# A change to a kernel

A Trainium2 kernel in Tile for eight cores. Each change is traced through the code before it is run; then its result is given, and at the end why.

## The inputs

From the reference program:

~~~python
D_MODEL = 1024
BATCH = 1
SEQ = 1024
DEPTH = 1
N_ATT_HEADS = 4
ATT_DK = 64
ATT_DV = 2 * ATT_DK
ATT_QK_W = N_ATT_HEADS * 2 * ATT_DK
ATT_V_W = N_ATT_HEADS * ATT_DV
Q_BLOCK = 128
CHUNK = 128
SGU_GROUPS = 4
SGU_GROUP_DIM = 128
SGU_W = SGU_GROUPS * SGU_GROUP_DIM
IN_W = 2 * ATT_QK_W + ATT_V_W + 2 * SGU_W
BRANCH_W = ATT_V_W + SGU_W
N_EXPERTS = 16
CAP_FACTOR = 2
D_FF_EXPERT = 2048
EPS = 1e-6
kernel_name = "hybrid_diffattn_sgu_ec_moe_encoder"
_drawn_inputs = setup_float32
def setup_float32(seed: int = 0) -> dict:
    key = jax.random.key(0)
    ks = jax.random.split(key, 24)
    f32 = jnp.float32
    L, D = DEPTH, D_MODEL
    nrm = lambda k, shape, scale: jax.random.normal(k, shape, f32) * scale
    return {
        "x": jax.random.normal(ks[0], (BATCH, SEQ, D), f32),
        "norm_mix_g": 1.0 + nrm(ks[1], (L, D), 0.02),
        "w_in": nrm(ks[2], (L, D, IN_W), D ** -0.5),
        "w_gate": nrm(ks[3], (L, D, 2 * D), D ** -0.5),
        "b_gate": nrm(ks[4], (L, 2 * D), 0.02),
        "lam_q1": nrm(ks[5], (L, ATT_DK), 0.1),
        "lam_k1": nrm(ks[6], (L, ATT_DK), 0.1),
        "lam_q2": nrm(ks[7], (L, ATT_DK), 0.1),
        "lam_k2": nrm(ks[8], (L, ATT_DK), 0.1),
        "subln_g": 1.0 + nrm(ks[9], (L, ATT_DV), 0.02),
        "sgu_ln_g": 1.0 + nrm(ks[10], (L, SGU_W), 0.02),
        "sgu_ln_b": nrm(ks[11], (L, SGU_W), 0.02),
        "sgu_w": nrm(ks[12], (L, SGU_GROUPS, CHUNK, CHUNK), CHUNK ** -0.5),
        "sgu_b": 1.0 + nrm(ks[13], (L, SGU_GROUPS, CHUNK), 0.02),
        "w_branch": nrm(ks[14], (L, BRANCH_W, D), (BRANCH_W // 2) ** -0.5),
        "w_out": nrm(ks[15], (L, D, D), D ** -0.5),
        "norm_ffn_g": 1.0 + nrm(ks[16], (L, D), 0.02),
        "w_router": nrm(ks[17], (L, D, N_EXPERTS), D ** -0.5),
        "w_e_gate": nrm(ks[18], (L, N_EXPERTS, D, D_FF_EXPERT), D ** -0.5),
        "w_e_up": nrm(ks[19], (L, N_EXPERTS, D, D_FF_EXPERT), D ** -0.5),
        "w_e_down": nrm(ks[20], (L, N_EXPERTS, D_FF_EXPERT, D), D_FF_EXPERT ** -0.5),
        "final_norm_g": 1.0 + nrm(ks[21], (D,), 0.02),
    }
def setup_float32(seed=0):
    import zlib
    import numpy as np
    out = dict(_drawn_inputs(seed))
    spreads = {}
    factors = {'b_gate': 8.0,
     'lam_q1': 8.0,
     'lam_k2': 3.091,
     'subln_g': 5.011,
     'sgu_ln_g': 6.726,
     'sgu_ln_b': 7.367,
     'sgu_b': 7.644,
     'norm_ffn_g': 4.49,
     'final_norm_g': 2.749}
    for name, (base, spread) in spreads.items():
        noise = np.random.default_rng([zlib.crc32(name.encode()), seed]).standard_normal(out[name].shape)
        drawn = base * np.exp(spread * noise) if base else spread * noise
        out[name] = __import__('jax').numpy.asarray(drawn.astype(out[name].dtype))
    for name, factor in factors.items():
        out[name] = (out[name] * factor).astype(out[name].dtype)
    return out
def setup_inputs():
    return {k: jnp.asarray(v).astype(jnp.bfloat16) for k, v in setup_float32(0).items()}
~~~

## The kernel

This version passes the check below.

~~~python
import numpy as np
import concourse.bass as bass
import concourse.tile as tile
from concourse import mybir
from concourse import libnrt
BF = mybir.dt.bfloat16
F16 = mybir.dt.float16
F32 = mybir.dt.float32
I32 = mybir.dt.int32
ACT = mybir.ActivationFunctionType
ALU = mybir.AluOpType
AX = mybir.AxisListType
G8 = [list(range(8))]
EPS = 1e-6
ALL = ("core_a", "core_b", "hbm")
def input_shard_spec():
    return {
        "x": (None, ALL, None),
        "w_e_gate": (None, ALL, None, None),
        "w_e_up": (None, ALL, None, None),
        "w_e_down": (None, ALL, None, None),
        "final_norm_g": (ALL,),
    }
def core_tables():
    pos = np.arange(1024, dtype=np.float32)
    r = np.arange(128, dtype=np.float32)
    aug = np.zeros((8, 3, 5, 1024), np.float16)
    bd = np.zeros((8, 128, 128), np.float16)
    for c in range(8):
        s = 2.0 ** (-2.0 * (c // 2 + 1))
        aug[c, 1, 0:2], aug[c, 2, 0:2] = -s * pos, 1.0
        aug[c, 0, 2:5] = 1.0
        aug[c, 1, 2], aug[c, 2, 2] = 1.0, s * pos
        aug[c, 1, 3], aug[c, 2, 3] = -1.0, -s * pos
        bd[c] = -s * np.abs(r[:, None] - r[None, :])
    return aug, bd
def sync_dep(tc, later, earlier):
    tc.add_manual_dep(
        later.ins, earlier.ins.name,
        mybir.DependencyInfo(mybir.DependencyClass.Sync, mybir.DependencyReason.DATA),
        reason="pace",
    )
def kernel(tc, ins, outs):
    nc = tc.nc
    out = outs[0]
    V, S, P, T = nc.vector, nc.scalar, nc.gpsimd, nc.tensor
    aug_np, bd_np = core_tables()
    augd = nc.inline_tensor(aug_np, name="augtab")
    bdd = nc.inline_tensor(bd_np, name="bdtab")
    cst = np.zeros((128, 256), np.float16)
    cst[:, 0:128] = np.eye(128)
    cst[:, 128:256] = np.arange(128)[None, :]
    cstd = nc.inline_tensor(cst, name="csttab")
    colt = np.zeros((128, 8, 2), np.float16)
    colt[:, :, 0] = np.arange(128)[:, None]
    colt[:, :, 1] = 128 * np.arange(8)[None, :]
    coltd = nc.inline_tensor(colt, name="colttab")
    kixd = nc.inline_tensor((1023 - np.arange(1024, dtype=np.int32)).reshape(8, 128, 1), name="kixtab")
    selt = np.zeros((6, 2, 128), np.float16)
    selt[0:3, 0], selt[3:6, 1] = 1.0, 1.0
    seld = nc.inline_tensor(selt, name="seltab")
    RING = 22
    ctx = []
    def pool(**kw):
        p = tc.tile_pool(**kw)
        ctx.append(p)
        return p.__enter__()
    cp = pool(name="const", bufs=1)
    wp = pool(name="wring", bufs=RING)
    sp = pool(name="scratch", bufs=1)
    ps_cm = tc.tile_pool(name="psum", bufs=1, space=bass.MemoryType.PSUM)
    psum = [ps_cm.__enter__()]
    def bank(shape, dt=F32, name="bk", tag="sm"):
        n = {"sm": 1, "av": 1, "s2": 2, "s1": 2, "big": 2}[tag]
        return psum[0].tile(shape, dt, name=name, tag=tag, bufs=n)
    rot = ["sm", "av", "s2", "s2"]
    rotc = [0]
    def sm(shape, dt=F32, name="smt", tag=None):
        if tag is None:
            tag = rot[rotc[0] % len(rot)]
            rotc[0] += 1
        return bank(shape, dt, name, tag)
    def big(shape, dt=F32, name="bigt"):
        return bank(shape, dt, name, "big")
    loads = []
    hold = {}
    def wload(src, shape):
        t = wp.tile([128, 2048], BF, name="wchunk", tag="w")
        a, b = shape
        v = t[:].rearrange("p (a b) -> p a b", a=a)
        i = nc.sync.dma_start(out=v, in_=src)
        lag = 2 if len(loads) < 8 else 3
        if len(loads) >= lag:
            sync_dep(tc, i, loads[-lag])
        if len(loads) in hold:
            sync_dep(tc, i, hold[len(loads)])
        loads.append(i)
        return v
    ms = tc.manual_schedule()
    ms.__enter__()
    S.preload_act_table_set("natural_log_exp_and_others")
    xt = cp.tile([128, 1024], BF, name="xt")
    nc.sync.dma_start(out=xt[:], in_=ins["x"][0])
    cf = cp.tile([128, 256], F16, name="cf")
    S.dma_start(out=cf[:], in_=cstd[:, 0:256])
    vec = cp.tile([8, 128], BF, name="vec")
    S.dma_start(out=vec[:], in_=ins["norm_mix_g"].rearrange("o (k p) -> (o k) p", p=128))
    vecb = cp.tile([25, 128], BF, name="vecb")
    wz = cp.tile([128, 512], BF, name="wz")
    V.memset(wz[:], 0.0)
    epsc = cp.tile([128, 1], F32, name="epsc")
    V.memset(epsc[:], EPS)
    pid = nc.gpsimd.partition_id()
    id16 = cf[:, 0:128]
    iota128 = cf[:, 128:256]
    win = ins["w_in"][0]
    def colchunk(w, c0):
        return wload(w[:, c0:c0 + 256].rearrange("(k p) f -> p k f", p=128), (8, 256))
    wq = [colchunk(win, 256 * i) for i in range(4)]
    dp_cm = tc.tile_pool(name="dense", bufs=1)
    dp = dp_cm.__enter__()
    aug = dp.tile([128, 5, 1024], F16, name="aug")
    V.memset(aug[64:128, :, :], 0.0)
    vaug = dp.tile([128, 8, 132], F16, name="vaug")
    V.memset(vaug[:, :, 128:132], 1.0)
    qa1, qa2, kL, kR, kD = (aug[:, i, :] for i in range(5))
    bdiag = dp.tile([128, 128], F16, name="bdiag")
    P.dma_start(out=aug[64:67, :, :], in_=augd[bass.ds(pid, 1)].rearrange("o r v f -> (o r) v f"))
    P.dma_start(out=bdiag[:], in_=bdd[bass.ds(pid, 1)].rearrange("o p f -> (o p) f"))
    def late_loads():
        lamv = dp.tile([128, 4, 64], BF, name="lamv")
        for i, n in enumerate(["lam_q1", "lam_k1", "lam_q2", "lam_k2"]):
            nc.sync.dma_start(out=lamv[:, i, :], in_=ins[n][0, :].partition_broadcast(128))
        wr = cp.tile([128, 8, 16], BF, name="wr")
        nc.sync.dma_start(out=wr[:], in_=ins["w_router"][0].rearrange("(k p) e -> p k e", p=128))
        sel = cp.tile([6, 2, 128], F16, name="sel")
        nc.sync.dma_start(out=sel[:], in_=seld[:, :, :])
        colb0 = cp.tile([128, 8, 2], F16, name="colb0")
        nc.sync.dma_start(out=colb0[:], in_=coltd[:, :, :])
        return lamv, wr, sel, colb0
    wus = [colchunk(win, 1536 + 256 * i) for i in range(4)]
    wq += [colchunk(win, 1024 + 256 * i) for i in range(2)]
    slg = dp.tile([128, 512], BF, name="slg")
    slb = dp.tile([128, 512], BF, name="slb")
    sbb = dp.tile([128, 512], BF, name="sbb")
    sw = dp.tile([128, 4, 128], BF, name="sw")
    nc.sync.dma_start(out=slg[:], in_=ins["sgu_ln_g"][0, :].partition_broadcast(128))
    nc.sync.dma_start(out=slb[:], in_=ins["sgu_ln_b"][0, :].partition_broadcast(128))
    nc.sync.dma_start(out=sw[:], in_=ins["sgu_w"][0].rearrange("g t s -> t g s"))
    nc.sync.dma_start(out=sbb[:], in_=ins["sgu_b"][0].rearrange("g t -> (g t)").partition_broadcast(128))
    P.dma_start(out=vecb[0:16, :], in_=ins["b_gate"].rearrange("o (k p) -> (o k) p", p=128))
    P.dma_start(out=vecb[16:24, :], in_=ins["norm_ffn_g"].rearrange("o (k p) -> (o k) p", p=128))
    kix = cp.tile([128, 1], I32, name="kix")
    P.dma_start(out=kix[:], in_=kixd[bass.ds(pid, 1)].rearrange("o p f -> (o p) f"))
    P.dma_start(out=vecb[24:25, :], in_=ins["subln_g"][:, :])
    wg = [colchunk(ins["w_gate"][0], 256 * i) for i in range(8)]
    lamv, wr, sel, colb0 = late_loads()
    wb = [colchunk(ins["w_branch"][0], 256 * i) for i in range(4)]
    wo = []
    for h in range(2):
        for c in range(2):
            wo.append(wload(ins["w_out"][0][512 * c:512 * c + 512, 512 * h:512 * h + 512].rearrange("(k p) f -> p k f", p=128), (4, 512)))
    iota1k = cp.tile([128, 1024], F16, name="iota1k")
    gfb = cp.tile([128, 1024], BF, name="gfb")
    nc.sync.dma_start(out=gfb[:], in_=ins["norm_ffn_g"][0, :].partition_broadcast(128))
    glb = cp.tile([128, 128], BF, name="glb")
    nc.sync.dma_start(out=glb[:], in_=ins["final_norm_g"][:].partition_broadcast(128))
    def expert_loads(e):
        g, u, d = [], [], []
        for j in range(8):
            g.append(colchunk(ins["w_e_gate"][0, e], 256 * j))
            u.append(colchunk(ins["w_e_up"][0, e], 256 * j))
        for h in range(2):
            for j in range(4):
                d.append(wload(ins["w_e_down"][0, e][512 * j:512 * j + 512, 512 * h:512 * h + 512].rearrange("(k p) f -> p k f", p=128), (4, 512)))
        return g, u, d
    idb = cp.tile([128, 128], BF, name="idb")
    V.tensor_copy(idb[:], id16)
    idf = cp.tile([128, 128], F32, name="idf")
    V.tensor_copy(idf[:], id16)
    junk = cp.tile([128, 1024], F32, name="junk")
    ss = cp.tile([128, 1], F32, name="ss")
    S.activation(junk[:], xt[:], ACT.Square, accum_out=ss[:])
    rstd = cp.tile([128, 1], F32, name="rstd")
    def rsqrt_act(dst, src, n):
        S.activation(dst, src, ACT.Ln, bias=epsc[:], scale=1.0 / n)
        S.activation(dst, dst, ACT.Exp, scale=-0.5)
    rsqrt_act(rstd[:], ss[:], 1024.0)
    def rsqrt(dst, src, n):
        m = list(dst.shape)
        y, xh, t = (sp.tile(m, F32, name="rq%d" % i, tag="rq%d" % i, bufs=2) for i in range(3))
        V.tensor_scalar(xh[:], src, 1.0 / n, EPS, ALU.mult, ALU.add)
        V.tensor_scalar(y[:].bitcast(I32), xh[:].bitcast(I32), 1, None, ALU.arith_shift_right)
        V.tensor_scalar(y[:].bitcast(I32), y[:].bitcast(I32), -1, 0x5F3759DF, ALU.mult, ALU.add)
        V.tensor_scalar(xh[:], xh[:], -0.5, None, ALU.mult)
        for it in range(2):
            if m[1] == 1:
                V.scalar_tensor_tensor(t[:], y[:], xh[:], y[:], ALU.mult, ALU.mult)
            else:
                V.tensor_tensor(t[:], y[:], y[:], ALU.mult)
                V.tensor_tensor(t[:], t[:], xh[:], ALU.mult)
            V.scalar_tensor_tensor(dst if it == 1 else y[:], t[:], 1.5, y[:], ALU.add, ALU.mult)
    def warm(n, tag="s1"):
        wt = bank([128, 512], F32, "wt", tag)
        for _ in range(n):
            T.matmul(wt[:], wz[:, 0:128], wz[:], start=True, stop=True)
    warm(7)
    vcol = cp.tile([128, 33], F32, name="vcol")
    vps = sm([128, 8], BF, name="vps", tag="av")
    T.transpose(vps[:], vec[:], idb[0:8, 0:8])
    V.tensor_copy(vcol[:, 0:8], vps[:])
    hT = dp.tile([128, 8, 128], F16, name="hT")
    for h in range(2):
        xps = sm([128, 4, 128], BF, name="xps", tag="s2")
        for k in range(4):
            T.transpose(xps[:, k, :], xt[:, 512 * h + 128 * k:512 * h + 128 * k + 128], idb[:])
        V.tensor_tensor(hT[:, 4 * h:4 * h + 4, :], xps[:], vcol[:, 4 * h:4 * h + 4].unsqueeze(2).broadcast_to([128, 4, 128]), ALU.mult)
    RB = dp.tile([128, 128], F32, name="RB")
    def projT(w2, tag=None):
        pt = sm([128, 4, 128], name="projT", tag=tag)
        for c in range(4):
            for k in range(8):
                T.matmul(pt[:, c, :], w2[c // 2][:, k, 128 * (c % 2):128 * (c % 2) + 128], hT[:, k, :], start=k == 0, stop=k == 7)
        return pt
    def projN_half(pt, w2, c):
        for k in range(8):
            T.matmul(pt[:, 256 * c:256 * c + 256], hT[:, k, :], w2[c][:, k, :], start=k == 0, stop=k == 7)
    def projN(w2):
        pt = sm([128, 512], name="projN")
        for c in range(2):
            projN_half(pt, w2, c)
        return pt
    qs = dp.tile([64, 8, 128], F16, name="qs")
    ks = dp.tile([64, 8, 128], F16, name="ks")
    vs = dp.tile([128, 8, 128], F16, name="vs")
    pq = projT(wq[0:2], "sm")
    rbp = bank([128, 128], F32, "rbp", "s1")
    T.matmul(rbp[:], rstd[:].broadcast_to([128, 128]), idf[:], start=True, stop=True)
    S.activation(RB[:], rbp[:], ACT.Copy)
    pk = projT(wq[2:4], "av")
    for dst, pt, sc in ((qs, pq, 0.125), (ks, pk, 1.0)):
        for c in range(2):
            rb = RB[64 * c:64 * c + 64, :].unsqueeze(1).broadcast_to([64, 4, 128])
            V.scalar_tensor_tensor(dst[:, c::2, :], pt[64 * c:64 * c + 64], sc, rb, ALU.mult, ALU.mult)
    with tc.collective(replica_groups=G8, shared_outs=[qa1[0:64, :], kL[0:64, :]], sems=1) as cc:
        (r,) = cc.sems
        n = cc.remote_dma_broadcast_einops(qa1[0:64, :].rearrange("p (r f) -> p r f", r=8), qs[:], remote_sem=r, rearrange="R p S f -> S p R f")
        n += cc.remote_dma_broadcast_einops(kL[0:64, :].rearrange("p (r f) -> p r f", r=8), ks[:], remote_sem=r, rearrange="R p S f -> S p R f")
        cc.wait_inc(r, n, acquire=[qa1[0:64, :], kL[0:64, :]])
    pu = projT(wus[0:2])
    uT = dp.tile([128, 512], F32, name="uT")
    uz = dp.tile([128, 4, 128], F32, name="uz")
    V.tensor_tensor(uz[:], pu[:], RB[:].unsqueeze(1).broadcast_to([128, 4, 128]), ALU.mult)
    S.activation(uT[:], uz[:].rearrange("p c t -> p (c t)"), ACT.Gelu)
    pss = sm([128, 512], name="projN")
    projN_half(pss, wus[2:4], 0)
    sguT = dp.tile([128, 4, 128], F16, name="sguT")
    def v_stage():
        pv = projN(wq[4:6])
        S.activation(vs[:, 0::2, :], pv[:].rearrange("p (h f) -> p h f", h=4), ACT.Copy, scale=rstd[:])
        V.tensor_copy(vs[:, 1::2, :], vs[:, 0::2, :])
        with tc.collective(replica_groups=G8, shared_outs=[vaug[:, :, 0:128]], sems=1) as cc:
            (r,) = cc.sems
            n = cc.remote_dma_broadcast_einops(vaug[:, :, 0:128], vs[:], remote_sem=r, rearrange="R p S f -> S p R f")
            cc.wait_inc(r, n, acquire=[vaug[:, :, 0:128]])
    snt = dp.tile([128, 512], F16, name="sn")
    swT = dp.tile([128, 4, 128], BF, name="swT")
    st6 = dp.tile([128, 6], F32, name="st6")
    mv = dp.tile([128, 2], F32, name="mv")
    srs = dp.tile([128, 1], F32, name="srs")
    def sgu_a():
        V.bn_stats(st6[:], sg[:])
        V.bn_aggr(mv[:], st6[:])
        yield
        y, xh, t = (dp.tile([128, 1], F32, name="sq%d" % i) for i in range(3))
        V.tensor_scalar(xh[:], mv[:, 1:2], EPS, None, ALU.add)
        V.tensor_scalar(y[:].bitcast(I32), xh[:].bitcast(I32), 1, None, ALU.arith_shift_right)
        yield
        V.tensor_scalar(y[:].bitcast(I32), y[:].bitcast(I32), -1, 0x5F3759DF, ALU.mult, ALU.add)
        V.tensor_scalar(xh[:], xh[:], -0.5, None, ALU.mult)
        yield
        for it in range(2):
            V.scalar_tensor_tensor(t[:], y[:], xh[:], y[:], ALU.mult, ALU.mult)
            yield
            V.scalar_tensor_tensor(srs[:] if it else y[:], t[:], 1.5, y[:], ALU.add, ALU.mult)
            yield
        V.tensor_scalar(sg[:], sg[:], mv[:, 0:1], srs[:], ALU.subtract, ALU.mult)
        yield
        V.tensor_tensor(sg[:], sg[:], slg[:], ALU.mult)
        yield
        V.tensor_tensor(snt[:], sg[:], slb[:], ALU.add)
        while True:
            yield
    def sgu_b():
        swp = sm([128, 4, 128], BF, name="swp", tag="sm")
        for g in range(4):
            T.transpose(swp[:, g, :], sw[:, g, :], idb[:])
        S.activation(swT[:], swp[:], ACT.Copy)
    def sgu_c():
        zps = sm([128, 4, 128], name="zps", tag="sm")
        for g in range(4):
            T.matmul(zps[:, g, :], snt[:, 128 * g:128 * g + 128], swT[:, g, :], start=True, stop=True)
        zb = dp.tile([128, 512], F32, name="zb")
        V.tensor_tensor(zb[:], zps[:].rearrange("p g t -> p (g t)"), sbb[:], ALU.add)
        V.tensor_tensor(sguT[:].rearrange("p g t -> p (g t)"), zb[:], uT[:], ALU.mult)
    tg = dp.tile([128, 16, 128], F32, name="tg")
    def gate_pe(gi, tag="sm", pg=None):
        if pg is None:
            pg = projT(wg[2 * gi:2 * gi + 2], tag=tag)
        gz = dp.tile([128, 4, 128], F32, name="gz", tag="gz", bufs=2)
        V.tensor_tensor(gz[:], pg[:], RB[:].unsqueeze(1).broadcast_to([128, 4, 128]), ALU.mult)
        return gi, gz
    def gate_act(gp, cs=range(4)):
        gi, gz = gp
        for c in cs:
            m = 4 * gi + c
            S.activation(tg[:, m, :], gz[:, c, :], ACT.Tanh, bias=bgh[:, m:m + 1], scale=0.5)
    V.tensor_copy(qa2[0:64, :], qa1[0:64, :])
    V.tensor_copy(kD[0:64, :], kL[0:64, :])
    V.tensor_copy(kR[0:64, :], kL[0:64, :])
    oall = dp.tile([128, 8, 128], F16, name="oall")
    negm = dp.tile([128, 8], F16, name="negm")
    rden = dp.tile([128, 8], F32, name="rden")
    s1t, s2t, pTt = {}, {}, {}
    def att_a(j):
        s1 = s1t[j] = bank([128, 1024], F32, "s1", "s1")
        a, b = 128 * j, 128 * j + 128
        for c0 in (0, 512):
            lo, hi = c0, min(c0 + 512, a)
            if lo < hi:
                T.matmul(s1[:, lo:hi], qa1[:, a:b], kL[:, lo:hi], start=True, stop=True)
            lo, hi = max(c0, b), c0 + 512
            if lo < hi:
                T.matmul(s1[:, lo:hi], qa1[:, a:b], kR[:, lo:hi], start=True, stop=True)
            if c0 <= a < c0 + 512:
                T.matmul(s1[:, a:b], qa1[:, a:b], kD[:, a:b], start=True, stop=False)
                T.matmul(s1[:, a:b], id16, bdiag[:], start=False, stop=True)
        V.tensor_reduce(negm[:, j:j + 1], s1[:], axis=AX.X, op=ALU.max, negate=True)
    def att_m(j):
        s2t[j] = sm([128, 4, 128], name="s2", tag="s2")
        mr = s2t[j][64:65, 0, :]
        T.matmul(mr, negm[:, j:j + 1], id16, start=True, stop=True)
        S.activation(qa2[64:65, 128 * j:128 * j + 128], mr, ACT.Copy)
    def att_b(j):
        a, b = 128 * j, 128 * j + 128
        pT = pTt[j] = dp.tile([128, 8, 128], F16, name="pT", tag="pT", bufs=4)
        for h in range(2):
            s2 = s2t[j] if h == 0 else sm([128, 4, 128], name="s2", tag="s2")
            for kt in range(4 * h, 4 * h + 4):
                kk = slice(128 * kt, 128 * kt + 128)
                kv = kL if kt < j else (kR if kt > j else kD)
                T.matmul(s2[:, kt % 4, :], kv[:, kk], qa2[:, a:b], start=True, stop=kt != j)
                if kt == j:
                    T.matmul(s2[:, kt % 4, :], id16, bdiag[:], start=False, stop=True)
            S.activation(pT[:, 4 * h:4 * h + 4, :], s2[:], ACT.Exp)
    def att_c(j, tag="av"):
        av = sm([128, 132], name="avt", tag=tag)
        for kt in range(8):
            T.matmul(av[:, 0:129], pTt[j][:, kt, :], vaug[:, kt, 0:129], start=kt == 0, stop=kt == 7)
        V.reciprocal(rden[:, j:j + 1], av[:, 128:129])
        V.tensor_scalar(oall[:, j, :], av[:, 0:128], rden[:, j:j + 1], None, ALU.mult)
    bgh = cp.tile([128, 16], F32, name="bgh")
    subg = cp.tile([128, 1], F32, name="subg")
    def vecb_cols():
        vpb = sm([128, 26], BF, name="vpb", tag="sm")
        T.transpose(vpb[:, 0:25], vecb[:], idb[0:25, 0:25])
        V.tensor_copy(vcol[:, 8:33], vpb[:, 0:25])
        V.tensor_scalar(bgh[:], vcol[:, 8:24], 0.5, None, ALU.mult)
        V.tensor_scalar(subg[:], vcol[:, 32:33], 1.0 - 0.2, None, ALU.mult)
    nlam = dp.tile([128, 1], F32, name="nlam")
    wrf = cp.tile([128, 8, 16], F32, name="wrf")
    gq = []
    def lam_a():
        lj = dp.tile([128, 2, 64], F32, name="lj")
        V.tensor_tensor(lj[:], lamv[:, 0::2, :], lamv[:, 1::2, :], ALU.mult)
        l2 = dp.tile([128, 2], F32, name="l2")
        V.tensor_reduce(l2[:], lj[:], axis=AX.X, op=ALU.add)
        le = dp.tile([128, 2], F32, name="le")
        S.activation(le[:], l2[:], ACT.Exp)
        return le
    def gate_fill(gi):
        g = gate_pe(gi)
        gq.extend([(g, (0, 1)), (g, (2, 3))])
    fill = {1: [sgu_b], 2: [vecb_cols], 3: [lambda: gate_fill(0)], 6: [sgu_c]}
    LAG = 3
    sgen = sgu_a()
    att_a(0)
    projN_half(pss, wus[2:4], 1)
    sg = dp.tile([128, 512], F32, name="sg")
    S.activation(sg[:], pss[:], ACT.Gelu, scale=rstd[:])
    S.preload_act_table_set("exp_and_others")
    next(sgen)
    att_a(1)
    next(sgen)
    cq = {3: [0], 4: [1, 2], 5: [3], 6: [4], 7: [5, 6, 7]}
    for j in range(8):
        att_m(j)
        if j < 6:
            att_a(j + 2)
            next(sgen)
        att_b(j)
        if j == 0:
            v_stage()
        if gq:
            gate_act(*gq.pop(0))
        for c in cq.get(j, []):
            att_c(c, "sm" if c == 6 else "av")
            next(sgen)
        for f in fill.get(j, []):
            f()
    le = lam_a()
    V.scalar_tensor_tensor(nlam[:], le[:, 1:2], -0.2, le[:, 0:1], ALU.add, ALU.subtract)
    V.tensor_tensor(wrf[:], wr[:], vcol[:, 24:32].unsqueeze(2).broadcast_to([128, 8, 16]), ALU.mult)
    orecv = dp.tile([128, 8, 128], F16, name="orecv")
    with tc.collective(replica_groups=G8, shared_outs=[orecv[:]], sems=1) as cc:
        (r,) = cc.sems
        n = cc.remote_dma_broadcast_einops(orecv[:], oall[:], remote_sem=r, rearrange="R p S f -> S p R f")
        cc.wait_inc(r, n, acquire=[orecv[:]])
    gate_act(gate_pe(1, "s2"))
    gate_act(gate_pe(2, "s2"))
    pg3 = projT(wg[6:8], tag="s2")
    msg = dp.tile([128, 8, 128], F32, name="msg")
    pysg = []
    for h in range(2):
        py = sm([128, 4, 128], name="py", tag=("sm", "av")[h])
        for c in range(4):
            w = wb[2 * h + c // 2]
            for k in range(4):
                T.matmul(py[:, c, :], w[:, 4 + k, 128 * (c % 2):128 * (c % 2) + 128], sguT[:, k, :], start=k == 0, stop=k == 3)
        pysg.append(py)
    at = dp.tile([128, 4, 128], F32, name="at")
    V.scalar_tensor_tensor(at[:], orecv[:, 1::2, :], nlam[:], orecv[:, 0::2, :], ALU.mult, ALU.add)
    ass = dp.tile([128, 4], F32, name="ass")
    asj = dp.tile([128, 2, 128], F32, name="asj")
    for h in range(4):
        V.scalar_tensor_tensor(asj[:, 1, :], at[:, h, :], 1.0, at[:, h, :], ALU.mult, ALU.mult, accum_out=ass[:, h:h + 1])
    rsqrt(ass[:], ass[:], 128.0)
    at16 = dp.tile([128, 4, 128], F16, name="at16")
    V.tensor_tensor(at16[:], at[:], ass[:].unsqueeze(2).broadcast_to([128, 4, 128]), ALU.mult)
    gate_act(gate_pe(3, pg=pg3))
    atp = sm([128, 4, 128], F16, name="atp", tag="s2")
    for h in range(4):
        T.transpose(atp[:, h, :], at16[:, h, :], id16)
    attT = dp.tile([128, 4, 128], F16, name="attT")
    V.tensor_scalar(attT[:], atp[:], subg[:], None, ALU.mult)
    for h in range(2):
        V.scalar_tensor_tensor(msg[:, 4 * h:4 * h + 4, :], tg[:, 8 + 4 * h:12 + 4 * h, :], 1.0, pysg[h][:], ALU.add, ALU.mult)
    mixT = dp.tile([128, 8, 128], F16, name="mixT")
    pys = []
    for h in range(2):
        py = sm([128, 4, 128], name="py", tag="s2")
        for c in range(4):
            w = wb[2 * h + c // 2]
            for k in range(4):
                T.matmul(py[:, c, :], w[:, k, 128 * (c % 2):128 * (c % 2) + 128], attT[:, k, :], start=k == 0, stop=k == 3)
        ya = dp.tile([128, 4, 128], F32, name="ya", tag="ya", bufs=2)
        V.scalar_tensor_tensor(ya[:], tg[:, 4 * h:4 * h + 4, :], 1.0, py[:], ALU.add, ALU.mult)
        V.tensor_tensor(mixT[:, 4 * h:4 * h + 4, :], ya[:], msg[:, 4 * h:4 * h + 4, :], ALU.add)
    x2 = cp.tile([128, 1024], F32, name="x2")
    ssq = dp.tile([128, 2], F32, name="ssq")
    x2T = dp.tile([128, 8, 128], F32, name="x2T")
    x2g = dp.tile([128, 1024], F32, name="x2g")
    h2b = cp.tile([128, 1024], BF, name="h2b")
    pos = [sm([128, 512], name="po", tag="s2"), sm([128, 512], name="po", tag="sm")]
    for kk in range(2):
        for h in range(2):
            for k in range(4 * kk, 4 * kk + 4):
                T.matmul(pos[h][:], mixT[:, k, :], wo[2 * h + kk][:, k % 4, :], start=k == 0, stop=k == 7)
    for h in range(2):
        hs = slice(512 * h, 512 * h + 512)
        V.scalar_tensor_tensor(x2[:, hs], pos[h][:], 0.5, xt[:, hs], ALU.mult, ALU.add)
        P.tensor_tensor(x2g[:, hs], x2[:, hs], gfb[:, hs], ALU.mult)
    lp = sm([128, 16], name="lp", tag="av")
    for h in range(2):
        hs = slice(512 * h, 512 * h + 512)
        S.activation(junk[:, hs], x2[:, hs], ACT.Square, accum_out=ssq[:, h:h + 1])
        xp = sm([128, 4, 128], name="xp", tag="s2")
        for k in range(4):
            T.transpose(xp[:, k, :], x2[:, 512 * h + 128 * k:512 * h + 128 * k + 128], idf[:])
        if h == 0:
            S.activation(x2T[:, 0:4, :], xp[:], ACT.Copy)
        else:
            V.tensor_copy(x2T[:, 4:8, :], xp[:])
    for k in range(8):
        T.matmul(lp[:], x2T[:, k, :], wrf[:, k, :], start=k == 0, stop=k == 7)
    warm(6)
    rs2 = cp.tile([128, 1], F32, name="rs2")
    V.tensor_tensor(rs2[:], ssq[:, 0:1], ssq[:, 1:2], ALU.add)
    rsqrt(rs2[:], rs2[:], 1024.0)
    nmx = dp.tile([128, 1], F32, name="nmx")
    V.tensor_reduce(nmx[:], lp[:], axis=AX.X, op=ALU.max, negate=True)
    V.tensor_tensor(nmx[:], nmx[:], rs2[:], ALU.mult)
    ex = dp.tile([128, 16], F32, name="ex")
    exs = dp.tile([128, 1], F32, name="exs")
    S.activation(ex[:], lp[:], ACT.Exp, bias=nmx[:], scale=rs2[:], accum_out=exs[:])
    rex = dp.tile([128, 1], F32, name="rex")
    V.reciprocal(rex[:], exs[:])
    aff = cp.tile([128, 16, 2], F32, name="aff")
    V.tensor_scalar(aff[:, :, 0], ex[:], rex[:], 1e-30, ALU.mult, ALU.max)
    ai = aff[:].bitcast(I32)
    V.scalar_tensor_tensor(ai[:, :, 1], ai[:, :, 0], -1024, kix[:].broadcast_to([128, 16]), ALU.bitwise_and, ALU.bitwise_or)
    pcs = dp.tile([128, 16, 3], BF, name="pcs")
    res = dp.tile([128, 16], F32, name="res")
    V.tensor_copy(pcs[:, :, 0], aff[:, :, 1])
    V.tensor_tensor(res[:], aff[:, :, 1], pcs[:, :, 0], ALU.subtract)
    V.tensor_copy(pcs[:, :, 1], res[:])
    V.tensor_tensor(pcs[:, :, 2], res[:], pcs[:, :, 1], ALU.subtract)
    apT = sm([48, 128], BF, name="apT", tag="sm")
    T.transpose(apT[:], pcs[:].rearrange("p e f -> p (e f)"), idb[:])
    warm(4)
    affT = cp.tile([48, 128], BF, name="affT")
    hold[37] = V.tensor_copy(affT[:], apT[:])
    S.activation(h2b[:], x2g[:], ACT.Copy, scale=rs2[:])
    affc = cp.tile([128, 8, 2, 2], F32, name="affc")
    affr = cp.tile([6, 8, 128], BF, name="affr")
    dp_cm.__exit__(None, None, None)
    ps_cm.__exit__(None, None, None)
    ps2_cm = tc.tile_pool(name="psum2", bufs=1, space=bass.MemoryType.PSUM, reuse_waits="tile")
    psum[0] = ps2_cm.__enter__()
    fp_cm = tc.tile_pool(name="ffn", bufs=1, reuse_waits="tile")
    fp = fp_cm.__enter__()
    h2all = fp.tile([128, 2, 8, 512], BF, name="h2all", tag="hx")
    x2r = fp.tile([128, 8, 128], F32, name="x2r")
    with tc.collective(replica_groups=G8, shared_outs=[affc[:], affr[:], h2all[:], x2r[:]], sems=4) as cc:
        r0, r1, r2, r3 = cc.sems
        n0 = cc.remote_dma_broadcast_einops(affr[:], affT[:], remote_sem=r0, rearrange="R (S e) t -> S e R t")
        n0 += cc.remote_dma_broadcast_einops(affc[:], aff[:].rearrange("p (s e) f -> p s e f", s=8), remote_sem=r0, rearrange="R p S e f -> S p R e f")
        n1 = cc.remote_dma_broadcast_einops(h2all[:, 0], h2b[:, 0:512], remote_sem=r1, repeat="R p f -> S p R f")
        n3 = cc.remote_dma_broadcast_einops(h2all[:, 1], h2b[:, 512:1024], remote_sem=r3, repeat="R p f -> S p R f")
        n2 = cc.remote_dma_broadcast_einops(x2r[:], x2[:].rearrange("p (s f) -> p s f", s=8), remote_sem=r2, rearrange="R p S f -> S p R f")
        cc.wait_inc(r0, n0, acquire=[affc[:], affr[:]])
        cc.wait_inc(r1, n1, acquire=[h2all[:, 0]])
        cc.wait_inc(r3, n3, acquire=[h2all[:, 1]])
        cc.wait_inc(r2, n2, acquire=[x2r[:]])
    for j in range(8):
        P.tensor_scalar(iota1k[:, 128 * j:128 * j + 128], iota128, float(128 * j), None, ALU.add)
    idx = cp.tile([128, 2], F32, name="idx")
    gval = cp.tile([128, 2], F32, name="gval")
    NA = 4
    st = {}
    def rank_pe(e):
        for bn in ("bp", "bd"):
          bp = st[e, bn] = big([128, 1024], name=bn)
          for h in range(2):
            T.matmul(bp[:, 512 * h:512 * h + 512], sel[:, e, :], affr[:].rearrange("p r t -> p (r t)")[:, 512 * h:512 * h + 512], start=True, stop=True)
    def rank_act(e):
        bp = st[e, "bp"]
        ca = st[e, "ca"] = fp.tile([128, NA + 1], F32, name="ca", tag="ca", bufs=2)
        cj = fp.tile([128, 1024], BF, name="cj", tag="cj")
        for j in range(NA):
            S.activation(cj[:], bp[:], ACT.Sign, bias=affc[:, j, e, 1:2], scale=-1.0, accum_out=ca[:, j:j + 1])
        S.activation(cj[:, 0:512], bp[:, 0:512], ACT.Sign, bias=affc[:, NA, e, 1:2], scale=-1.0, accum_out=ca[:, NA:NA + 1])
    def rank_cnt(e):
        bp, ca = st[e, "bd"], st[e, "ca"]
        cd = fp.tile([128, 8 - NA], F32, name="cd", tag="cd", bufs=2)
        dj = fp.tile([128, 1024], BF, name="dj", tag="dj")
        for j in range(NA, 8):
            c = 512 if j == NA else 0
            V.tensor_scalar(dj[:, c:], bp[:, c:], affc[:, j, e, 1:2], 0.0, ALU.is_gt, ALU.add, accum_out=cd[:, j - NA:j - NA + 1])
        rk = fp.tile([128, 8], F32, name="rk", tag="rk", bufs=2)
        V.tensor_scalar(rk[:, 0:NA], ca[:, 0:NA], -0.5, 511.5, ALU.mult, ALU.add)
        V.tensor_copy(rk[:, NA + 1:], cd[:, 1:])
        V.tensor_scalar(rk[:, NA:NA + 1], ca[:, NA:NA + 1], -0.5, 256.0, ALU.mult, ALU.add)
        V.tensor_tensor(rk[:, NA:NA + 1], rk[:, NA:NA + 1], cd[:, 0:1], ALU.add)
        Pm = st[e, "Pm"] = fp.tile([128, 8, 128], BF, name="Pm", tag="Pm", bufs=2)
        for j in range(8):
            V.tensor_scalar(Pm[:, j, :], iota128, rk[:, j:j + 1], None, ALU.is_equal)
    def cols(e):
        ce = st[e, "ce"] = fp.tile([128, 8, 4], BF, name="ce", tag="ce", bufs=2)
        P.tensor_copy(ce[:, :, 2:4], colb0[:])
        P.tensor_copy(ce[:, :, 0], affc[:, :, e, 0])
        alo = fp.tile([128, 8], F32, name="alo", tag="alo", bufs=2)
        P.tensor_tensor(alo[:], affc[:, :, e, 0], ce[:, :, 0], ALU.subtract)
        P.tensor_copy(ce[:, :, 1], alo[:])
    def gather(e):
        Pm, ce = st[e, "Pm"], st[e, "ce"]
        xsT = st[e, "xsT"] = fp.tile([128, 8, 128], BF, name="xsT", tag="xsT", bufs=2)
        for h in range(2):
            gp = sm([128, 4, 128], name="gp")
            for d in range(4):
                for j in range(8):
                    T.matmul(gp[:, d, :], h2all[:, h, j, 128 * d:128 * d + 128], Pm[:, j, :], start=j == 0, stop=j == 7)
            V.tensor_copy(xsT[:, 4 * h:4 * h + 4, :], gp[:])
        ip = sm([128, 4], name="ip")
        for j in range(8):
            T.matmul(ip[:], Pm[:, j, :], ce[:, j, :], start=j == 0, stop=j == 7)
        ips = fp.tile([128, 4], F32, name="ips", tag="ips", bufs=2)
        V.tensor_copy(ips[:], ip[:])
        V.tensor_tensor(gval[:, e:e + 1], ips[:, 0:1], ips[:, 1:2], ALU.add)
        V.tensor_tensor(idx[:, e:e + 1], ips[:, 2:3], ips[:, 3:4], ALU.add)
    W = {e: expert_loads(e) for e in range(2)}
    idxa = cp.tile([128, 8, 2], F32, name="idxa")
    xs = fp.tile([128, 520], F32, name="xs")
    def gateup(e, f4):
        wge, wue, _ = W[e]
        if f4 == 0:
            st[e, "hid"] = fp.tile([128, 16, 128], BF, name="hid", tag="hid", bufs=2)
        pa = sm([128, 4, 128], name="pa")
        pb = sm([128, 4, 128], name="pb")
        for dst, w in ((pa, wge), (pb, wue)):
            for c in range(4):
                wc = w[2 * f4 + c // 2]
                for k in range(8):
                    T.matmul(dst[:, c, :], wc[:, k, 128 * (c % 2):128 * (c % 2) + 128], st[e, "xsT"][:, k, :], start=k == 0, stop=k == 7)
        sa = fp.tile([128, 4, 128], F32, name="sa", tag="sa", bufs=2)
        S.activation(sa[:], pa[:], ACT.Silu)
        V.tensor_tensor(st[e, "hid"][:, 4 * f4:4 * f4 + 4, :], sa[:], pb[:], ALU.mult)
    def down(e):
        wde = W[e][2]
        ysb = fp.tile([128, 8, 128], BF, name="ysb", tag="ysb", bufs=2)
        for h in range(2):
            pd = sm([128, 512], name="pd")
            for f in range(16):
                T.matmul(pd[:], st[e, "hid"][:, f, :], wde[4 * h + f // 4][:, f % 4, :], start=f == 0, stop=f == 15)
            S.activation(ysb[:, 4 * h:4 * h + 4, :].rearrange("p a b -> p (a b)"), pd[:], ACT.Copy, scale=gval[:, e:e + 1])
        yr = st[e, "yr"] = fp.tile([128, 8, 128], BF, name="yr", tag="yr", bufs=2)
        with tc.collective(replica_groups=G8, shared_outs=[yr[:]], sems=1) as cc:
            (r,) = cc.sems
            n = cc.remote_dma_broadcast_einops(yr[:], ysb[:], remote_sem=r, rearrange="R p S f -> S p R f")
            cc.wait_inc(r, n, acquire=[yr[:]])
    def onehot(e, rng):
        if (e, "PT") not in st:
            st[e, "PT"] = fp.tile([128, 8, 1024], BF, name="PT", tag="PT")
        for rr in rng:
            V.tensor_scalar(st[e, "PT"][:, rr, :], iota1k[:], idxa[:, rr, e:e + 1], None, ALU.is_equal)
    def combine(e):
        comb = big([128, 8, 128], name="comb")
        for i in range(8):
            for rr in range(8):
                T.matmul(comb[:, i, :], st[e, "PT"][:, rr, 128 * i:128 * i + 128], st[e, "yr"][:, rr, :], start=rr == 0, stop=rr == 7)
        V.tensor_tensor(x2r[:], comb[:], x2r[:], ALU.add)
    cols(0)
    cols(1)
    rank_pe(0)
    rank_act(0)
    warm(8, "sm")
    warm(8, "s2")
    rank_cnt(0)
    rank_pe(1)
    rank_act(1)
    gather(0)
    gateup(0, 0)
    rank_cnt(1)
    gateup(0, 1)
    gateup(0, 2)
    gather(1)
    with tc.collective(replica_groups=G8, shared_outs=[idxa[:]], sems=1) as cc:
        (r,) = cc.sems
        n = cc.remote_dma_broadcast_einops(idxa[:], idx[:], remote_sem=r, repeat="R p f -> S p R f")
        cc.wait_inc(r, n, acquire=[idxa[:]])
    for f4 in range(3, 4):
        gateup(0, f4)
        onehot(0, range(0, 4))
        if f4 > 1:
            onehot(0, range(4 * f4 - 8, 4 * f4 - 4))
    down(0)
    gateup(1, 0)
    gateup(1, 1)
    pieces = [(0, 1, 0), (1, 1, 65), (2, 2, 130), (4, 2, 260), (6, 2, 390)]
    x3 = fp.tile([128, 4160], F32, name="x3", tag="hx")
    x3p = [x3[:, 8 * o:8 * (o + 65 * ni)].rearrange("p (r f) -> p r f", r=8) for _, ni, o in pieces]
    P.memset(x3[:], 0.0)
    combine(0)
    gateup(1, 2)
    onehot(1, range(0, 4))
    gateup(1, 3)
    onehot(1, range(4, 8))
    down(1)
    warm(11, "av")
    S.preload_act_table_set("natural_log_exp_and_others")
    x3f = fp.tile([128, 8, 128], F32, name="x3f")
    sqj = fp.tile([128, 128], F32, name="sqj")
    for p, (i0, ni, o) in enumerate(pieces):
        cb = sm([128, 2, 128], name="cb", tag="s2")
        for i in range(ni):
            for rr in range(8):
                q = 128 * (i0 + i)
                T.matmul(cb[:, i, :], st[1, "PT"][:, rr, q:q + 128], st[1, "yr"][:, rr, :], start=rr == 0, stop=rr == 7)
        pp = slice(i0, i0 + ni)
        V.tensor_tensor(x3f[:, pp, :], cb[:, 0:ni], x2r[:, pp, :], ALU.add)
        for i in range(ni):
            S.activation(sqj[:], x3f[:, i0 + i, :], ACT.Square, accum_out=xs[:, o + 64 * ni + i:o + 64 * ni + i + 1])
        V.tensor_tensor(xs[:, o:o + 64 * ni].bitcast(BF).rearrange("p (i f) -> p i f", i=ni), x3f[:, pp, :], glb[:].unsqueeze(1).broadcast_to([128, ni, 128]), ALU.mult)
    NP = len(pieces)
    with tc.collective(replica_groups=G8, shared_outs=[x3[:]], sems=NP) as cc:
        for arm in tc.SwitchCoreId([mybir.EngineType.Pool], n=128):
            me = arm.logical % 8
            base = arm.logical - me
            root = libnrt.logical_to_physical_core_id(base)
            to = libnrt.PhysicalAddress.from_phys(root)
            mask = libnrt.get_dma_mask_from_physical(arm.pa.phys, root)
            for p, (i0, ni, o) in enumerate(pieces):
                cc.remote_dma(x3p[p][:, me, :], xs[:, o:o + 65 * ni], remote_sem=cc.sems[p], pid=to.pnc, routing_id=to.rid, dma_engine_mask=mask)
            if me == 0:
                tot = sum(bin(libnrt.get_dma_mask_from_physical(libnrt.logical_to_physical_core_id(base + r), root)).count("1") for r in range(8))
                for p in range(NP):
                    cc.wait_inc(cc.sems[p], tot, acquire=[x3p[p]])
    fss = fp.tile([128, 8], F32, name="fss")
    for p, (i0, ni, o) in enumerate(pieces):
        pp = slice(i0, i0 + ni)
        V.tensor_reduce(fss[:, pp], x3p[p][:, :, 64 * ni:65 * ni].rearrange("p r i -> p i r"), axis=AX.X, op=ALU.add)
        rsqrt_act(fss[:, pp], fss[:, pp], 1024.0)
        oi = fp.tile([128, 2, 1024], BF, name="oi", tag="oi", bufs=3)
        for i in range(ni):
            V.tensor_scalar(oi[:, i, :].rearrange("p (r f) -> p r f", r=8), x3p[p][:, :, 64 * i:64 * i + 64].bitcast(BF), fss[:, i0 + i:i0 + i + 1], None, ALU.mult)
        nc.sync.dma_start(out=out[0, 128 * i0:128 * (i0 + ni), :].rearrange("(i p) d -> p i d", p=128), in_=oi[:, 0:ni])
    ms.__exit__(None, None, None)
    fp_cm.__exit__(None, None, None)
    ps2_cm.__exit__(None, None, None)
    for p in reversed(ctx):
        p.__exit__(None, None, None)
~~~

## The check

Each version is built for the chip and then run in the instruction-level simulator with its race detector on. The run must end, and the outputs must be finite and agree with the reference within bounds. A version can fail by a data race, a semaphore race, a deadlock, NaN or inf, wrong values, a read of memory that it has not written, or a refusal by the build. The simulator fills memory that was never written with NaN and refuses most reads of bytes that still belong to an earlier tile. Tile gives a tile its slot at its first write; tiles of one tag take their slots in the order in which the code first writes them, while other ready work may be reordered; a deadlock over slots is found when the kernel is built.

## Change 1, to the kernel above

~~~diff
--- before.py
+++ after.py
@@ -216,7 +216,7 @@
             T.transpose(xps[:, k, :], xt[:, 512 * h + 128 * k:512 * h + 128 * k + 128], idb[:])
         V.tensor_tensor(hT[:, 4 * h:4 * h + 4, :], xps[:], vcol[:, 4 * h:4 * h + 4].unsqueeze(2).broadcast_to([128, 4, 128]), ALU.mult)
     RB = dp.tile([128, 128], F32, name="RB")
-    def projT(w2, tag=None):
+    def projT(w2, tag=None, hT=hT):
         pt = sm([128, 4, 128], name="projT", tag=tag)
         for c in range(4):
             for k in range(8):
@@ -304,17 +304,17 @@
         V.tensor_tensor(zb[:], zps[:].rearrange("p g t -> p (g t)"), sbb[:], ALU.add)
         V.tensor_tensor(sguT[:].rearrange("p g t -> p (g t)"), zb[:], uT[:], ALU.mult)
     tg = dp.tile([128, 16, 128], F32, name="tg")
-    def gate_pe(gi, tag="sm", pg=None):
-        if pg is None:
-            pg = projT(wg[2 * gi:2 * gi + 2], tag=tag)
-        gz = dp.tile([128, 4, 128], F32, name="gz", tag="gz", bufs=2)
-        V.tensor_tensor(gz[:], pg[:], RB[:].unsqueeze(1).broadcast_to([128, 4, 128]), ALU.mult)
-        return gi, gz
+    hTn = dp.tile([128, 8, 128], F16, name="hTn")
+    def norm_h(h):
+        hs = slice(4 * h, 4 * h + 4)
+        V.tensor_tensor(hTn[:, hs, :], hT[:, hs, :], RB[:].unsqueeze(1).broadcast_to([128, 4, 128]), ALU.mult)
+    def gate_pe(gi, tag="sm"):
+        return gi, projT(wg[2 * gi:2 * gi + 2], tag=tag, hT=hTn)
     def gate_act(gp, cs=range(4)):
-        gi, gz = gp
+        gi, pg = gp
         for c in cs:
             m = 4 * gi + c
-            S.activation(tg[:, m, :], gz[:, c, :], ACT.Tanh, bias=bgh[:, m:m + 1], scale=0.5)
+            S.activation(tg[:, m, :], pg[:, c, :], ACT.Tanh, bias=bgh[:, m:m + 1], scale=0.5)
     V.tensor_copy(qa2[0:64, :], qa1[0:64, :])
     V.tensor_copy(kD[0:64, :], kL[0:64, :])
     V.tensor_copy(kR[0:64, :], kL[0:64, :])
@@ -337,15 +337,18 @@
                 T.matmul(s1[:, a:b], id16, bdiag[:], start=False, stop=True)
         V.tensor_reduce(negm[:, j:j + 1], s1[:], axis=AX.X, op=ALU.max, negate=True)
     def att_m(j):
-        s2t[j] = sm([128, 4, 128], name="s2", tag="s2")
-        mr = s2t[j][64:65, 0, :]
+        if j < 6:
+            s2t[j] = sm([128, 4, 128], name="s2", tag="s2")
+            mr = s2t[j][64:65, 0, :]
+        else:
+            mr = bank([128, 128], F32, "mr", "s1")[64:65, :]
         T.matmul(mr, negm[:, j:j + 1], id16, start=True, stop=True)
         S.activation(qa2[64:65, 128 * j:128 * j + 128], mr, ACT.Copy)
     def att_b(j):
         a, b = 128 * j, 128 * j + 128
         pT = pTt[j] = dp.tile([128, 8, 128], F16, name="pT", tag="pT", bufs=4)
         for h in range(2):
-            s2 = s2t[j] if h == 0 else sm([128, 4, 128], name="s2", tag="s2")
+            s2 = s2t[j] if h == 0 and j < 6 else sm([128, 4, 128], name="s2", tag="s2")
             for kt in range(4 * h, 4 * h + 4):
                 kk = slice(128 * kt, 128 * kt + 128)
                 kv = kL if kt < j else (kR if kt > j else kD)
@@ -358,7 +361,7 @@
         for kt in range(8):
             T.matmul(av[:, 0:129], pTt[j][:, kt, :], vaug[:, kt, 0:129], start=kt == 0, stop=kt == 7)
         V.reciprocal(rden[:, j:j + 1], av[:, 128:129])
-        V.tensor_scalar(oall[:, j, :], av[:, 0:128], rden[:, j:j + 1], None, ALU.mult)
+        return V.tensor_scalar(oall[:, j, :], av[:, 0:128], rden[:, j:j + 1], None, ALU.mult)
     bgh = cp.tile([128, 16], F32, name="bgh")
     subg = cp.tile([128, 1], F32, name="subg")
     def vecb_cols():
@@ -381,7 +384,7 @@
     def gate_fill(gi):
         g = gate_pe(gi)
         gq.extend([(g, (0, 1)), (g, (2, 3))])
-    fill = {1: [sgu_b], 2: [vecb_cols], 3: [lambda: gate_fill(0)], 6: [sgu_c]}
+    fill = {1: [sgu_b, lambda: norm_h(0)], 2: [vecb_cols, lambda: norm_h(1)], 3: [lambda: gate_fill(0)], 6: [sgu_c]}
     LAG = 3
     sgen = sgu_a()
     att_a(0)
@@ -394,7 +397,10 @@
     next(sgen)
     cq = {3: [0], 4: [1, 2], 5: [3], 6: [4], 7: [5, 6, 7]}
     for j in range(8):
-        att_m(j)
+        if j < 7:
+            att_m(j)
+        if j == 6:
+            att_m(7)
         if j < 6:
             att_a(j + 2)
             next(sgen)
@@ -404,10 +410,11 @@
         if gq:
             gate_act(*gq.pop(0))
         for c in cq.get(j, []):
-            att_c(c, "sm" if c == 6 else "av")
+            olast = att_c(c, "sm" if c in (2, 6) else "av")
             next(sgen)
         for f in fill.get(j, []):
             f()
+    sync_dep(tc, loads[24], olast)
     le = lam_a()
     V.scalar_tensor_tensor(nlam[:], le[:, 1:2], -0.2, le[:, 0:1], ALU.add, ALU.subtract)
     V.tensor_tensor(wrf[:], wr[:], vcol[:, 24:32].unsqueeze(2).broadcast_to([128, 8, 16]), ALU.mult)
@@ -418,7 +425,8 @@
         cc.wait_inc(r, n, acquire=[orecv[:]])
     gate_act(gate_pe(1, "s2"))
     gate_act(gate_pe(2, "s2"))
-    pg3 = projT(wg[6:8], tag="s2")
+    gate_act(gate_pe(3, "s2"))
+    S.preload_act_table_set("natural_log_exp_and_others")
     msg = dp.tile([128, 8, 128], F32, name="msg")
     pysg = []
     for h in range(2):
@@ -437,14 +445,13 @@
     rsqrt(ass[:], ass[:], 128.0)
     at16 = dp.tile([128, 4, 128], F16, name="at16")
     V.tensor_tensor(at16[:], at[:], ass[:].unsqueeze(2).broadcast_to([128, 4, 128]), ALU.mult)
-    gate_act(gate_pe(3, pg=pg3))
+    for h in range(2):
+        V.scalar_tensor_tensor(msg[:, 4 * h:4 * h + 4, :], tg[:, 8 + 4 * h:12 + 4 * h, :], 1.0, pysg[h][:], ALU.add, ALU.mult)
     atp = sm([128, 4, 128], F16, name="atp", tag="s2")
     for h in range(4):
         T.transpose(atp[:, h, :], at16[:, h, :], id16)
     attT = dp.tile([128, 4, 128], F16, name="attT")
     V.tensor_scalar(attT[:], atp[:], subg[:], None, ALU.mult)
-    for h in range(2):
-        V.scalar_tensor_tensor(msg[:, 4 * h:4 * h + 4, :], tg[:, 8 + 4 * h:12 + 4 * h, :], 1.0, pysg[h][:], ALU.add, ALU.mult)
     mixT = dp.tile([128, 8, 128], F16, name="mixT")
     pys = []
     for h in range(2):
@@ -486,7 +493,7 @@
     warm(6)
     rs2 = cp.tile([128, 1], F32, name="rs2")
     V.tensor_tensor(rs2[:], ssq[:, 0:1], ssq[:, 1:2], ALU.add)
-    rsqrt(rs2[:], rs2[:], 1024.0)
+    rsqrt_act(rs2[:], rs2[:], 1024.0)
     nmx = dp.tile([128, 1], F32, name="nmx")
     V.tensor_reduce(nmx[:], lp[:], axis=AX.X, op=ALU.max, negate=True)
     V.tensor_tensor(nmx[:], nmx[:], rs2[:], ALU.mult)
@@ -696,14 +703,23 @@
                 for p in range(NP):
                     cc.wait_inc(cc.sems[p], tot, acquire=[x3p[p]])
     fss = fp.tile([128, 8], F32, name="fss")
-    for p, (i0, ni, o) in enumerate(pieces):
+    def fin_ss(p):
+        i0, ni, o = pieces[p]
         pp = slice(i0, i0 + ni)
         V.tensor_reduce(fss[:, pp], x3p[p][:, :, 64 * ni:65 * ni].rearrange("p r i -> p i r"), axis=AX.X, op=ALU.add)
         rsqrt_act(fss[:, pp], fss[:, pp], 1024.0)
+    def fin_out(p):
+        i0, ni, o = pieces[p]
         oi = fp.tile([128, 2, 1024], BF, name="oi", tag="oi", bufs=3)
         for i in range(ni):
             V.tensor_scalar(oi[:, i, :].rearrange("p (r f) -> p r f", r=8), x3p[p][:, :, 64 * i:64 * i + 64].bitcast(BF), fss[:, i0 + i:i0 + i + 1], None, ALU.mult)
         nc.sync.dma_start(out=out[0, 128 * i0:128 * (i0 + ni), :].rearrange("(i p) d -> p i d", p=128), in_=oi[:, 0:ni])
+    fin_ss(0)
+    fin_ss(1)
+    for p in range(NP):
+        if p >= 1 and p + 1 < NP:
+            fin_ss(p + 1)
+        fin_out(p)
     ms.__exit__(None, None, None)
     fp_cm.__exit__(None, None, None)
     ps2_cm.__exit__(None, None, None)
~~~

### Trace

1. The diff, hunk by hunk.
 - `projT` gains a parameter `hT=hT`, the moving operand.
 - `gate_pe` loses `gz` (dense pool, 2 bufs of 2 KiB). It gains `hTn` (F16, 2 KiB), written by `norm_h(0)` and `norm_h(1)`. `gate_act` now reads the PSUM tile `pg` itself.
 - `att_m` takes tag `s2` for j < 6 and a tile `mr` of tag `s1` for j = 6, 7. `att_b` takes a fresh `s2` tile there.
 - `att_c` returns its last vector instruction.
 - `fill` adds `norm_h` at j = 1 and j = 2.
 - The loop issues `att_m(7)` at j = 6. `att_c` uses tag `sm` for c = 2 and c = 6.
 - A sync dependency is added from `olast` to `loads[24]`.
 - Gate 3 is issued whole on `s2`, followed by a table preload. The `msg` loop moves up.
 - `rs2` uses `rsqrt_act`.
 - The final loop is split into `fin_ss` and `fin_out`.

2. `hTn` before its readers. `norm_h(0)` runs in the fill of j = 1 and writes blocks 0 to 3. `norm_h(1)` runs at j = 2 and writes blocks 4 to 7. The first reader is `gate_fill(0)` at j = 3, with k = 0 to 7. Every block is written by then. `hT` and `RB` are written before the attention loop. The default `hT=hT` binds at the definition, after `hT` exists.
 Arithmetic: RB holds rstd per token along the free axis, and the token is the last axis of `hT`, so scaling before the product equals scaling after it, apart from F16 rounding. The operands are SBUF on VectorE. This closes.

3. Lifetime of `pg`, tag `sm`, which has one buffer (`{"sm": 1, ...}`). Before the change, `V.tensor_tensor(gz[:], pg[:], ...)` was the only read of `pg` and came inside `gate_pe`, so the slot was free at once. Now the reads are the four `S.activation(tg[:, m, :], pg[:, c, :], ACT.Tanh, ...)`. `gate_fill(0)` queues them in two parts: `gq.extend([(g, (0, 1)), (g, (2, 3))])`.

4. Trips of the loop with `gq`.
 - j = 3: the pop finds nothing, because the fill comes last. The fill then writes `pg` into the sm slot.
 - j = 4: `att_m(4)`, `att_a(6)`, `att_b(4)`; one pop issues Tanh for c = 0, 1. Then `cq[4] = [1, 2]`: `att_c(1, "av")` and `att_c(2, "sm")`.
 - j = 5: `att_m(5)`, `att_a(7)`, `att_b(5)`; the second pop issues Tanh for c = 2, 3.
 So the first write of `avt` for c = 2 asks for the only sm slot while two reads of `pg` are still to come in the code. Can those reads go first?

5. The two engines' orders.
 TensorE at j = 4 comes to `T.matmul(av[:, 0:129], pTt[j][:, kt, :], ...)` for c = 2. It needs the sm slot, hence the release of `pg`, hence Tanh c = 3.
 ScalarE has, between Tanh c = 1 and Tanh c = 2: `S.activation(qa2[64:65, ...], mr, ACT.Copy)` of `att_m(5)`, then two Exp of `att_b(5)`.
 That Copy needs `T.matmul(mr, negm[:, j:j + 1], id16, ...)` for j = 5, which stands on TensorE behind the `att_c(2)` matmuls. The Trainium skill states that TensorE's matmuls start and complete in program order and that ScalarE's queue is strict FIFO. So TensorE waits for ScalarE's Tanh, ScalarE waits for the j = 5 matmul, and that matmul waits behind `att_c(2)`. The cycle is closed if each engine keeps code order.

6. Is code order kept when the queues are built? The body lies inside `ms = tc.manual_schedule()`. The hand interleaving (`next(sgen)`, `projN_half(pss, wus[2:4], 1)` between two `att_a`, table preloads at chosen points) suggests a per-engine code order. A scheduler free to pull Tanh c = 2, 3 ahead of the `att_m(5)` Copy would escape, since both read only `pg` and `bgh`, which is written at j = 2. That is one open door. The printed lines do not show the inside of `manual_schedule`, but its name and the way it is used point to a fixed order.

7. Is waiting on a release that appears later in the code already fatal? No: with `RING = 22`, the 23rd `wload` is written in code before `projT(wq[0:2], "sm")` reads slot 0. The sync queue waits alone there, and no reader needs anything behind it. Step 5 differs because the releasing reader depends on the waiting queue itself.

8. Other uses of sm. At j = 6, `sgu_c` runs after c = 4 on av. At j = 7, c = 6 takes sm after the `zps` read. At j = 1 and j = 2, `swp` and `vpb` are read at once. Only c = 2 meets a live tile.

9. `mr` on `s1`, two buffers. The s1 tiles of j = 6 and j = 7 are read only by `V.tensor_reduce`, issued in `att_a` at j = 4 and j = 5. `att_m(6)` and `att_m(7)` follow at j = 6. `negm` column 7 is written at j = 5. Row 64 columns for j = 7 in `qa2` are written before `att_b(7)`. The two `s2` tiles per `att_b` are freed by their Exp. This closes.

10. `sync_dep(tc, loads[24], olast)`. Counting: 4 + 4 + 2 + 8 + 4 gives 22, so 24 is the third `wo` chunk. It waits for `att_c(7)`. Behind it on sync are `wo[3]`, `gfb`, `glb` and the expert chunks, none used in attention. `lamv`, `wr`, `sel` and `colb0` come before it. No cycle starts here.

11. The tail of the mixing part. Gates 1, 2 and 3 on `s2` are each read wholly by `gate_act` before a third s2 tile needs a slot. `msg` reads `pysg`, held in sm and av; the next sm and av tiles (`po`, `lp`) come later. `tg` blocks 8 to 15 are written by gates 2 and 3 before `msg`. `rsqrt_act(rs2)` runs Ln and Exp in place with `epsc`, the same value as `rsqrt`.

12. `fin_ss(0)`, `fin_ss(1)`, then p = 0: out 0; p = 1: ss 2, out 1; p = 2: ss 3, out 2; p = 3: ss 4, out 3; p = 4: out 4. Each `fss` slice is written before its use. This closes. Space shrinks by 2 KiB in the dense pool.

13. Weighing. The one fault is the sm slot: `att_c(2, "sm")` at j = 4 against the Tanh of `pg` at j = 5. It is certain under per-engine code order and absent if the Tanh may be moved ahead. Since slots are resolved when the kernel is built, a cycle should be reported there, before any value is computed. The forecast is a deadlock.

Verdict before the run: it deadlocks (chance of passing: 13 in 100).

### Result

The version deadlocked.

~~~text
concourse.bass_interp.DeadlockException: Deadlock detected!
Tile avt_640 (needed by I-641, InstMatmult from kernel.py::362) is waiting for a slot of tag 'sm' of pool 'psum' (bufs=1); all of that tag's slots are held by projT_569.
If the tiles on a line above must be live at the same time, raise bufs= for their tag or give some of them another tag.
Core 0, ins I-205, InstDMACopy from kernel.py::91 deadlocked waiting for instruction I-772, InstTensorScalarPtr from kernel.py::364 to complete in instruction I-205
Core 0, ins I-207, InstDMACopy from kernel.py::91 deadlocked waiting for instruction I-205, InstDMACopy from kernel.py::91 to start in instruction I-207
Core 0, ins I-210, InstDMACopy from kernel.py::165 deadlocked waiting for instruction I-207, InstDMACopy from kernel.py::91 to start in instruction I-210
Core 0, ins I-212, InstDMACopy from kernel.py::167 deadlocked waiting for instruction I-210, InstDMACopy from kernel.py::165 to start in instruction I-212
Core 0, ins I-642, InstMatmult from kernel.py::362 deadlocked waiting for instruction I-641, InstMatmult from kernel.py::362 to start in instruction I-642
Core 0, ins I-643, InstMatmult from kernel.py::362 deadlocked waiting for instruction I-642, InstMatmult from kernel.py::362 to start in instruction I-643
Core 0, ins I-647, InstMatmult from kernel.py::362 deadlocked waiting for instruction I-646, InstMatmult from kernels/til
~~~

## Trying a fix

Steps 4 and 5 found it: `avt_640`, needed by I-641, is the `att_c(2, "sm")` tile, and `projT_569` is `pg` of `gate_fill(0)`. The wait of I-205 on I-772 only follows. Tile c = 2 needs a slot that `pg` does not hold: `av`.

~~~diff
--- before.py
+++ after.py
@@ -411,5 +411,5 @@
             gate_act(*gq.pop(0))
         for c in cq.get(j, []):
-            olast = att_c(c, "sm" if c in (2, 6) else "av")
+            olast = att_c(c, "sm" if c == 6 else "av")
             next(sgen)
         for f in fill.get(j, []):
~~~

At j = 4 the `av` tile of c = 1 is read by VectorE instructions already issued, so c = 2 gets that slot and TensorE reaches `att_m(5)`. The next `sm` tile after `pg` is `zps` at j = 6, past both Tanh parts. No space is added. What remains open is the edge from `loads[24]` to a later instruction, and rounding through `hTn` and `rsqrt_act`; both look harmless. Chance of passing: 85 in 100.

The patched version passed the check.

The run confirms the repair: with c = 2 on `av` the cycle is gone, and no second fault shows in the check; the patched version was not run on a chip. The patch cures the fault and adds no explicit order. It gives up one part of the change: c = 1 and c = 2 share the one `av` buffer again, so the first matmul of c = 2 again waits for the reads of the c = 1 tile. The `loads[24]` edge and the rounding through `hTn` and `rsqrt_act` passed with it.

## Why change 1 failed

A one-buffer tag hands over its slot only after the last read of the tile in it, and, where each engine keeps code order, that read must not stand behind work that the next writer's queue has to produce after that write. `bank` gives `sm` one buffer. Before the change, one `V.tensor_tensor` inside `gate_pe` read `pg` and wrote `gz`, and c = 2 used `av`. After it, the last read of `pg` is a Tanh behind the Copy of `att_m(5)`, and the matmul which that Copy reads stands on TensorE behind the matmuls of c = 2, which wait for the slot of `pg`. The route through `att_m(5)` rests on the code, since the printed message does not name it.

On a chip. The build stops while the instructions are being ordered, so no program exists and nothing reaches a chip.

The trace in hindsight. The forecast was right, and steps 4 and 5 decided it. Recounted: 26 chunks precede the experts and `loads[24]` is the third `wo` chunk; the dense pool loses 4 KiB of `gz` and gains 2 KiB of `hTn`.

Step 6 rested on the unprinted inside of `manual_schedule`; the deadlock bears out that the later Tanh was not moved ahead of the `att_m(5)` Copy. Step 10, that `sync_dep` starts no cycle, is borne out by the patched version, which keeps that dependency and passes.

To carry over. When a change delays the last read of a tile, as by reading it in place instead of copying it out at once, find the later first write that needs its slot (with one buffer, the next tile of the tag), and check whether that read stands on its engine behind something the new writer's queue must produce after that write.
